# A change to a kernel

A Trainium2 kernel in Tile. Each change is traced through the code before it is run; then its result is given, and at the end why.

## The inputs

From the reference program:

~~~python
D_MODEL = 1024
BATCH = 1
SEQ = 1024
DEPTH = 1
ATT_HEADS = 8
ATT_HEAD_DIM = 64
ATT_WIDTH = ATT_HEADS * ATT_HEAD_DIM
ATT_PATTERNS = ((128, 1), (512, 4), (2048, 16))
ATT_BLOCK = 128
SSD_HEADS = 8
SSD_HEAD_DIM = 64
SSD_WIDTH = SSD_HEADS * SSD_HEAD_DIM
SSD_GROUPS = 2
SSD_STATE = 128
SSD_CHUNK = 128
SSD_CONV_CH = SSD_WIDTH + 2 * SSD_GROUPS * SSD_STATE
DT_MIN = 0.001
DT_MAX = 0.1
LRU_WIDTH = 512
LRU_BLOCKS = 8
LRU_BLOCK_W = LRU_WIDTH // LRU_BLOCKS
LRU_C = 8.0
CONV_WIDTH = 4
D_MIX = ATT_WIDTH + SSD_WIDTH + LRU_WIDTH
IN_COLS = 3 * ATT_WIDTH + SSD_WIDTH + SSD_CONV_CH + SSD_HEADS + 2 * LRU_WIDTH
D_FF = ((8 * D_MODEL + 3 * 256 - 1) // (3 * 256)) * 256
NORM_EPS = 1e-6
SSD_NORM_EPS = 1e-5
kernel_name = 'hybrid_dilated_attn_ssd_rglru_block'
~~~

The reference program's inputs, by name, type and shape:

~~~text
x: float32 [1, 1024, 1024]
norm_mix: float32 [1, 1024]
w_in: float32 [1, 1024, 4104]
ssd_conv_w: float32 [1, 4, 1024]
ssd_conv_b: float32 [1, 1024]
ssd_dt_bias: float32 [1, 8]
ssd_a_log: float32 [1, 8]
ssd_d: float32 [1, 8]
ssd_norm: float32 [1, 512]
lru_conv_w: float32 [1, 4, 512]
lru_conv_b: float32 [1, 512]
lru_wa: float32 [1, 8, 64, 64]
lru_ba: float32 [1, 512]
lru_wx: float32 [1, 8, 64, 64]
lru_bx: float32 [1, 512]
lru_lambda: float32 [1, 512]
w_out: float32 [1, 1536, 1024]
norm_ffn: float32 [1, 1024]
w_gate: float32 [1, 1024, 2816]
w_up: float32 [1, 1024, 2816]
w_down: float32 [1, 2816, 1024]
norm_final: float32 [1024]
~~~

## The kernel

This version passes the check below.

~~~python
from contextlib import ExitStack
import concourse.bass as bass
import concourse.tile as tile
from concourse import mybir
from concourse._compat import with_exitstack
F32 = mybir.dt.float32
F32R = mybir.dt.float32r
AF = mybir.ActivationFunctionType
ALU = mybir.AluOpType
AX = mybir.AxisListType
PSUM = bass.MemoryType.PSUM
DRAM = bass.MemoryType.DRAM
P = 128
S = 1024
H2 = 512
KD = 8
NH = 8
NFF = 22
PC = {}
_o = 0
for _n, _w in (("g_mix", 8), ("g_ffn", 8), ("g_fin", 8), ("scw", 32), ("scb", 8), ("lcw", 16), ("lcb", 4),
               ("lba", 4), ("lbx", 4), ("lam", 4), ("snorm", 4), ("dskip", 4), ("dtb", 8), ("alog", 8)):
    PC[_n] = (_o, _w)
    _o += _w
NPC = _o
@with_exitstack
def tile_hybrid_block(ctx: ExitStack, tc: tile.TileContext, xT, w_in, w_dt, w_out, w_gu, w_dn, lru_g, prm,
                      c_ident, c_tri, c_sel, c_last, c_alibi, outT, probe=None, stop=None):
    nc = tc.nc
    V, A, G, T = nc.vector, nc.scalar, nc.gpsimd, nc.tensor
    dma = nc.sync.dma_start
    const = ctx.enter_context(tc.tile_pool(name="const", bufs=1))
    hp = ctx.enter_context(tc.tile_pool(name="hp", bufs=16))
    ep = ctx.enter_context(tc.tile_pool(name="ep", bufs=4))
    wp = ctx.enter_context(tc.tile_pool(name="wp", bufs=2))
    sm = ctx.enter_context(tc.tile_pool(name="sm", bufs=2))
    dr = ctx.enter_context(tc.tile_pool(name="dr", bufs=1, space=DRAM))
    psm = ctx.enter_context(tc.tile_pool(name="psm", bufs=2, space=PSUM))
    pctx = ExitStack()
    ps2 = pctx.enter_context(tc.tile_pool(name="ps2", bufs=2, space=PSUM))
    ps1 = pctx.enter_context(tc.tile_pool(name="ps1", bufs=2, space=PSUM))
    def slot(pool, tag, dt=F32, bufs=None):
        return pool.tile([P, S], dt, name=tag, tag=tag, bufs=bufs)
    def ev():
        return slot(ep, "e")
    def f(ap):
        return ap.bitcast(F32)
    def sub(eng, out, a, b):
        eng.tensor_tensor(out=out, in0=a, in1=b, op=ALU.subtract)
    def mul(eng, out, a, b):
        eng.tensor_tensor(out=out, in0=a, in1=b, op=ALU.mult)
    def add(eng, out, a, b):
        eng.tensor_tensor(out=out, in0=a, in1=b, op=ALU.add)
    def act(out, in_, func, **kw):
        A.activation(out=out, in_=in_, func=func, **kw)
    def split(src, hi, lo, le=None):
        act(hi, src, AF.Copy)
        sub(le or V, lo, src, f(hi))
    wcount = [0]
    def wload(src, n=S):
        st = wp.tile([P, S], F32, name="wst", tag="wst", bufs=2)
        dma(out=st[:, :n], in_=src)
        hi = wp.tile([P, S], F32R, name="whi", tag="whi")
        lo = wp.tile([P, S], F32R, name="wlo", tag="wlo")
        wcount[0] += 1
        split(st[:, :n], hi[:, :n], lo[:, :n], G if wcount[0] % 3 == 0 else V)
        return hi, lo
    def proj_unit(ps, whi, wlo, ahi, alo, nk, half, first=True, last=True):
        sl = slice(half * H2, half * H2 + H2)
        n, tot = 0, 3 * nk
        for k in range(nk):
            ws = slice(k * P, k * P + P)
            for w, a in ((whi, ahi[k]), (whi, alo[k]), (wlo, ahi[k])):
                T.matmul(ps, lhsT=w[:, ws], rhs=a[:, sl], start=(first and n == 0), stop=(last and n == tot - 1))
                n += 1
    pr = const.tile([P, NPC], F32, name="pr")
    def pc(name, i=0, n=1, rows=slice(0, P)):
        o, w = PC[name]
        return pr[rows, o + i:o + i + n]
    ident = const.tile([P, P], F32, name="ident")
    tri = const.tile([P, P], F32, name="tri")
    elast = const.tile([P, P], F32, name="elast")
    ones = const.tile([P, P], F32, name="ones")
    rB = const.tile([P, S], F32, name="rB", tag="rB")
    V.memset(ones, 1.0)
    def rsqrt_small(out, sums, n, eps):
        w = out.shape[-1]
        v = sm.tile([P, 8], F32, name="rv", tag="rv")[:, :w]
        y = sm.tile([P, 8], F32, name="ry", tag="ry")[:, :w]
        V.tensor_scalar(out=v, in0=sums, scalar1=1.0 / n, scalar2=eps, op0=ALU.mult, op1=ALU.add)
        act(y, v, AF.Sqrt)
        V.reciprocal(out=out, in_=y)
        mul(V, y, out, out)
        mul(V, y, y, v)
        V.tensor_scalar(out=y, in0=y, scalar1=-0.5, scalar2=1.5, op0=ALU.mult, op1=ALU.add)
        mul(V, out, out, y)
    def rnorm(sums, out, n, eps, ps1, ps2):
        pn = ps1.tile([P, 8], F32, name="p1", tag="p1")
        for tb in range(8):
            T.matmul(pn[:, tb:tb + 1], lhsT=sums[:, tb * P:tb * P + P], rhs=ones[:, 0:1], start=True, stop=True)
        rn = sm.tile([P, 8], F32, name="rn", tag="rn")
        rsqrt_small(rn, pn, n, eps)
        pb = ps2.tile([P, S], F32, name="p2", tag="p2")
        for tb in range(8):
            rb = sm.tile([P, P], F32, name="rb", tag="rb")
            V.tensor_scalar(out=rb, in0=ones, scalar1=rn[:, tb:tb + 1], scalar2=None, op0=ALU.mult)
            T.matmul(pb[:, tb * P:tb * P + P], lhsT=rb, rhs=ident, start=True, stop=True)
        V.tensor_copy(out, pb)
    dma(out=pr, in_=prm)
    hhi, hlo = [], []
    with tc.tile_pool(name="np", bufs=2) as npool:
        ssum = [slot(npool, "ssum"), slot(npool, "ssum")]
        for k in range(KD):
            xt = slot(npool, "xt", bufs=4)
            dma(out=xt, in_=xT[k * P:k * P + P, :])
            if k == 0:
                dma(out=ident, in_=c_ident)
            hi, lo = slot(hp, "h", F32R), slot(hp, "h", F32R)
            act(hi, xt, AF.Copy, scale=pc("g_mix", k))
            V.scalar_tensor_tensor(out=lo, in0=xt, scalar=pc("g_mix", k), in1=f(hi), op0=ALU.mult, op1=ALU.subtract)
            hhi.append(hi)
            hlo.append(lo)
            if k < 2:
                act(ssum[k], xt, AF.Square)
            else:
                sq = slot(npool, "sq")
                act(sq, xt, AF.Square)
                add((V, G)[k % 2], ssum[k % 2], ssum[k % 2], sq)
        add(V, ssum[0], ssum[0], ssum[1])
        rnorm(ssum[0], rB, 1024.0, 1e-6, ps1, ps2)
    if probe:
        probe("rB", rB)
    dma(out=tri, in_=c_tri)
    dma(out=elast, in_=c_last)
    def in_proj(chunk, dst):
        whi, wlo = wload(w_in[chunk])
        for hf in range(2):
            ps = psm.tile([P, H2], F32, name="mm", tag="mm")
            proj_unit(ps, whi, wlo, hhi, hlo, KD, hf)
            sl = slice(hf * H2, hf * H2 + H2)
            mul(V, dst[:, sl], ps, rB[:, sl])
    def softplus_small(dst, x, shape, neg=False):
        t = [sm.tile(shape, F32, name=f"sp{i}", tag=f"sp{i}", bufs=1) for i in range(5)]
        y, d, w, w2, q = t
        act(y, x, AF.Abs)
        act(y, y, AF.Exp, scale=-1.0)
        V.tensor_scalar(out=d, in0=y, scalar1=2.0, scalar2=None, op0=ALU.add)
        V.reciprocal(out=d, in_=d)
        mul(V, w, y, d)
        mul(V, w2, w, w)
        V.tensor_scalar(out=q, in0=w2, scalar1=2.0 / 17.0, scalar2=2.0 / 15.0, op0=ALU.mult, op1=ALU.add)
        for c in (13.0, 11.0, 9.0, 7.0, 5.0, 3.0, 1.0):
            mul(V, q, q, w2)
            V.tensor_scalar(out=q, in0=q, scalar1=2.0 / c, scalar2=None, op0=ALU.add)
        mul(V, q, q, w)
        V.tensor_scalar(out=d, in0=x, scalar1=(-1.0 if neg else 1.0), scalar2=0.0, op0=ALU.mult, op1=ALU.max)
        add(V, dst, d, q)
    def conv(y, x, wname, bname, c):
        act(y, x, AF.Identity, scale=pc(wname, 4 * c + 3), bias=pc(bname, c))
        for k in range(3):
            d = 3 - k
            V.scalar_tensor_tensor(out=y[:, d:], in0=x[:, :S - d], scalar=pc(wname, 4 * c + k), in1=y[:, d:],
                                   op0=ALU.mult, op1=ALU.add)
    yspill = dr.tile([4, P, S], F32, name="yspill")
    qkv = dr.tile([12, P, S], F32, name="qkv")
    ssd_ctx = ExitStack()
    sp = ssd_ctx.enter_context(tc.tile_pool(name="sp", bufs=1))
    xs = sp.tile([P, 4, S], F32, name="xs")
    bct = sp.tile([P, 4, S], F32, name="bct")
    sel = sp.tile([40, NH * P], F32R, name="sel")
    acT = sp.tile([40, S], F32R, name="acT")
    selst = ev()
    dma(out=selst[:40, :], in_=c_sel)
    act(sel, selst[:40, :], AF.Copy)
    clam = const.tile([P, 4], F32, name="clam")
    softplus_small(clam, pc("lam", 0, 4), [P, 4], neg=True)
    V.tensor_scalar(out=clam, in0=clam, scalar1=-8.0, scalar2=None, op0=ALU.mult)
    with tc.tile_pool(name="lp", bufs=1) as lp:
        gst = ev()
        V.memset(gst, 0.0)
        gv = gst.rearrange("p (m c x) -> p m c x", m=2, c=4)
        for b in range(2):
            dma(out=gv[64 * b:64 * b + 64, :, :, 64 * b:64 * b + 64],
                in_=lru_g.rearrange("m (c b) k x -> b k m c x", b=2)[b])
        ghi, glo = slot(lp, "ghi", F32R), slot(lp, "glo", F32R)
        split(gst, ghi, glo)
        for c in range(4):
            xp = ev()
            in_proj(28 + c, xp)
            g = slot(lp, "g")
            in_proj(24 + c, g)
            xc = slot(lp, "xc", bufs=2)
            conv(xc, xp, "lcw", "lcb", c)
            xh, xl = slot(lp, "xh", F32R), slot(lp, "xl", F32R)
            split(xc, xh, xl)
            ri = []
            for m, bname in ((0, "lba"), (1, "lbx")):
                t = slot(lp, "ri", bufs=2)
                pg = ps2.tile([P, S], F32, name="p2", tag="p2")
                ws = slice((4 * m + c) * P, (4 * m + c) * P + P)
                for hf in range(2):
                    sl = slice(hf * H2, hf * H2 + H2)
                    for n, (w, a) in enumerate(((ghi, xh), (ghi, xl), (glo, xh))):
                        T.matmul(pg[:, sl], lhsT=w[:, ws], rhs=a[:, sl], start=(n == 0), stop=(n == 2))
                act(t, pg, AF.Sigmoid, bias=pc(bname, c))
                ri.append(t)
            r, i = ri
            a, a2 = slot(lp, "la"), slot(lp, "la2")
            act(a, r, AF.Exp, scale=clam[:, c:c + 1])
            act(r, r, AF.Tanh, scale=clam[:, c:c + 1])
            mul(G, i, i, xc)
            act(a2, a, AF.Square)
            V.scalar_tensor_tensor(out=a2, in0=a2, scalar=1.0, in1=r, op0=ALU.add, op1=ALU.mult)
            act(a2, a2, AF.Sqrt, scale=-1.0)
            mul(V, i, a2, i)
            V.tensor_tensor_scan(out=a2, data0=a, data1=i, initial=0.0, op0=ALU.mult, op1=ALU.add)
            act(g, g, AF.Gelu_apprx_tanh)
            mul(V, g, a2, g)
            dma(out=yspill[c], in_=g)
            if probe:
                probe(f"lru{c}", g)
    wd = ev()
    dma(out=wd[:, :64], in_=w_dt)
    wdt = const.tile([P, KD, 40], F32R, name="wdt")
    V.memset(f(wdt), 0.0)
    wdv = wd[:, :64].rearrange("p (k c) -> p k c", c=8)
    act(wdt[:, :, 0:8], wdv, AF.Copy)
    sub(V, wdt[:, :, 32:40], wdv, f(wdt[:, :, 0:8]))
    dtr = ev()[0:8, :]
    pd = ps2.tile([P, S], F32, name="p2", tag="p2")
    for hf in range(2):
        sl = slice(hf * H2, hf * H2 + H2)
        for k in range(KD):
            T.matmul(pd[0:40, sl], lhsT=wdt[:, k, :], rhs=hhi[k][:, sl], start=(k == 0), stop=(k == KD - 1))
            if k < KD - 1:
                T.matmul(pd[0:8, sl], lhsT=wdt[:, k + 1, 0:8], rhs=hlo[k + 1][:, sl], start=False, stop=False)
            if k == 0:
                T.matmul(pd[0:8, sl], lhsT=wdt[:, 0, 0:8], rhs=hlo[0][:, sl], start=False, stop=False)
    act(dtr, pd[32:40, :], AF.Copy)
    add(V, dtr, pd[0:8, :], dtr)
    mul(V, dtr, dtr, rB[0:8, :])
    pt = ps1.tile([P, 64], F32, name="p1", tag="p1")
    for c in range(8):
        T.transpose(pt[:, 8 * c:8 * c + 8], dtr[:, c * P:c * P + P], ident[0:8, 0:8])
    dt = const.tile([P, 8, NH], F32, name="dt")
    add(V, dt, pt.rearrange("p (c h) -> p c h", h=8), pc("dtb", 0, 8).unsqueeze(1).broadcast_to([P, 8, NH]))
    dtf = dt.rearrange("p c h -> p (c h)")
    softplus_small(dtf, dtf, [P, 64])
    ab = const.tile([P, 8], F32, name="ab")
    act(ab, pc("alog", 0, 8), AF.Exp)
    V.tensor_scalar(out=ab, in0=ab, scalar1=-1.0, scalar2=None, op0=ALU.mult)
    da = const.tile([P, 8, NH], F32, name="da")
    mul(V, da, dt, ab.unsqueeze(1).broadcast_to([P, 8, NH]))
    pa = ps1.tile([P, 64], F32, name="p1", tag="p1")
    T.matmul(pa, lhsT=tri, rhs=da.rearrange("p c h -> p (c h)"), start=True, stop=True)
    acs = const.tile([P, 8, NH], F32, name="acs")
    V.tensor_copy(acs.rearrange("p c h -> p (c h)"), pa)
    pl = ps1.tile([P, 64], F32, name="p1", tag="p1")
    T.matmul(pl, lhsT=elast, rhs=acs.rearrange("p c h -> p (c h)"), start=True, stop=True)
    dec = const.tile([P, 8, NH], F32, name="dec")
    cdec = const.tile([P, 8, NH], F32, name="cdec")
    act(cdec.rearrange("p c h -> p (c h)"), pl, AF.Exp)
    sub(V, dec, pl.rearrange("p (c h) -> p c h", h=8), acs)
    act(dec, dec, AF.Exp)
    pat = ps2.tile([P, S], F32, name="p2", tag="p2")
    for c in range(8):
        T.transpose(pat[0:8, c * P:c * P + P], acs[:, c, :], ident)
    V.memset(f(acT), 0.0)
    act(acT[0:8, :], pat[0:8, :], AF.Copy)
    sub(V, acT[32:40, :], pat[0:8, :], f(acT[0:8, :]))
    if probe:
        probe("dt", dt)
        probe("acs", acs)
    for c in (4, 5, 6, 7, 0, 1, 2, 3):
        xp = ev()
        in_proj(16 + c, xp)
        y = bct[:, c - 4, :] if c >= 4 else xs[:, c, :]
        conv(y, xp, "scw", "scb", c)
        act(y, y, AF.Silu)
    pctx.close()
    dsk = pc("dskip", 0, 4)
    wctx = ExitStack()
    wk = wctx.enter_context(tc.tile_pool(name="wk", bufs=2))
    psw = wctx.enter_context(tc.tile_pool(name="psw", bufs=1, space=PSUM))
    prevf, prevs = [None, None], [None, None]
    def ssd_front(c, g):
        cs = slice(c * P, c * P + P)
        hs = slice(4 * g, 4 * g + 4)
        bc = wk.tile([P, 2, 2, P], F32R, name="bc", tag="bc")
        split(bct[:, g::2, cs], bc[:, 0], bc[:, 1], G)
        pA = psw.tile([P, 512], F32, name="pA", tag="pA", bufs=2)
        for p in range(2):
            T.transpose(pA[:, p * P:p * P + P], xs[:, 2 * g + p, cs], ident)
        T.transpose(pA[:, 256:384], bct[:, g, cs], ident)
        for n, (w, a) in enumerate(((0, 0), (0, 1), (1, 0))):
            T.matmul(pA[:, 384:512], lhsT=bc[:, w, 0, :], rhs=bc[:, a, 1, :], start=(n == 0), stop=(n == 2))
        xd = wk.tile([P, 2, 4, 64], F32, name="xd", tag="xd")
        mul(V, xd[:, 0], pA[:, 0:256].rearrange("p (h d) -> p h d", h=4),
            dt[:, c, hs].unsqueeze(2).broadcast_to([P, 4, 64]))
        xds = wk.tile([P, 2, 4, 64], F32R, name="xds", tag="xds")
        split(xd[:, 0], xds[:, 0], xds[:, 1])
        gm = wk.tile([P, P], F32, name="gm", tag="gm")
        mul(V, gm, pA[:, 384:512], tri)
        xg = xs[:, 2 * g:2 * g + 2, cs]
        mul(G, xg, xg, dsk[:, 2 * g:2 * g + 2].unsqueeze(2).broadcast_to([P, 2, P]))
        prev = prevs[g]
        if c < 7:
            bt = wk.tile([P, 2, P], F32R, name="bt", tag="bt")
            split(pA[:, 256:384], bt[:, 0], bt[:, 1])
            mul(G, xd[:, 1], xd[:, 0], dec[:, c, hs].unsqueeze(2).broadcast_to([P, 4, 64]))
            xws = wk.tile([P, 2, 256], F32R, name="xws", tag="xws")
            split(xd[:, 1].rearrange("p h d -> p (h d)"), xws[:, 0], xws[:, 1], G)
            pS = psw.tile([P, 256], F32, name="pS", tag="pS")
            for n, (w, a) in enumerate(((0, 0), (0, 1), (1, 0))):
                T.matmul(pS, lhsT=bt[:, w], rhs=xws[:, a], start=(n == 0), stop=(n == 2))
            nf = wk.tile([P, 4, 64], F32, name="nf", tag="nf", bufs=4)
            psv = pS.rearrange("p (h d) -> p h d", h=4)
            if c > 0:
                mul(G, nf, prevf[g], cdec[:, c, hs].unsqueeze(2).broadcast_to([P, 4, 64]))
                add(V, nf, psv, nf)
            else:
                V.tensor_copy(nf, psv)
            prevf[g] = nf
            prevs[g] = wk.tile([P, 2, 256], F32R, name="prevs", tag="prevs", bufs=4)
            split(nf.rearrange("p h d -> p (h d)"), prevs[g][:, 0], prevs[g][:, 1], G)
        return bc, xds, gm, prev
    def ssd_back(c, g, bc, xds, gm, prev):
        cs = slice(c * P, c * P + P)
        pB = psw.tile([P, 4, P], F32, name="pB", tag="pB")
        for e in range(4):
            h = 4 * g + e
            T.matmul(pB[:, e, :], lhsT=sel[:, h * P:h * P + P], rhs=acT[:, cs], start=True, stop=True)
        mt = wk.tile([P, 4, P], F32, name="mt", tag="mt")
        for e in range(4):
            V.tensor_scalar(out=mt[:, e, :], in0=pB[:, e, :], scalar1=acs[:, c, 4 * g + e:4 * g + e + 1],
                            scalar2=0.0, op0=ALU.subtract, op1=ALU.min)
        xg = xs[:, 2 * g:2 * g + 2, cs]
        if c > 0:
            yx = wk.tile([P, 2, 2, P], F32, name="yx", tag="yx")
            for e in range(2):
                es = slice(64 * e, 64 * e + 64)
                act(yx[es, 1], pB[es].rearrange("p (a e) i -> p a e i", e=2)[:, :, e, :], AF.Exp)
            pO = psw.tile([P, 2, P], F32, name="pO", tag="pO")
            for p in range(2):
                ws = slice(p * P, p * P + P)
                for n, (w, a) in enumerate(((0, 0), (0, 1), (1, 0))):
                    T.matmul(pO[:, p, :], lhsT=prev[:, w, ws], rhs=bc[:, a, 1, :], start=(n == 0), stop=(n == 2))
            mul(V, yx[:, 0], pO, yx[:, 1])
            add(G, xg, xg, yx[:, 0])
        act(mt, mt, AF.Exp)
        mul(V, mt, mt, gm.unsqueeze(1).broadcast_to([P, 4, P]))
        mh = wk.tile([P, 4, P], F32R, name="mh", tag="mh")
        ml = wk.tile([P, 4, P], F32R, name="ml", tag="ml")
        split(mt, mh, ml)
        pY = psw.tile([64, 4, P], F32, name="pY", tag="pY")
        for e in range(4):
            for n, (w, a) in enumerate(((0, mh), (0, ml), (1, mh))):
                T.matmul(pY[:, e, :], lhsT=xds[:, w, e, :], rhs=a[:, e, :], start=(n == 0), stop=(n == 2))
        for e in range(2):
            es = slice(64 * e, 64 * e + 64)
            add(V, xg[es], pY.rearrange("p (a e) i -> p a e i", e=2)[:, :, e, :], xg[es])
    units = [(c, g) for c in range(8) for g in range(2)]
    fr = ssd_front(*units[0])
    for u, (c, g) in enumerate(units):
        nx = ssd_front(*units[u + 1]) if u + 1 < len(units) else None
        ssd_back(c, g, *fr)
        fr = nx
    wctx.close()
    if probe:
        for p in range(4):
            probe(f"ssdy{p}", xs[:, p, :])
    pctx = ExitStack()
    ps2 = pctx.enter_context(tc.tile_pool(name="ps2b", bufs=2, space=PSUM))
    ps1 = pctx.enter_context(tc.tile_pool(name="ps1b", bufs=2, space=PSUM))
    def qkv_chunk(j):
        t = ev()
        in_proj(j, t)
        if j < 8:
            dma(out=qkv[j], in_=t)
            return
        vt = ev()
        for hf in range(2):
            pv = ps1.tile([P, H2], F32, name="p1", tag="p1")
            for tb in range(4):
                o = (4 * hf + tb) * P
                T.transpose(pv[:, tb * P:tb * P + P], t[:, o:o + P], ident)
            act(vt[:, hf * H2:hf * H2 + H2], pv, AF.Copy)
        dma(out=qkv[j], in_=vt)
    for p in range(4):
        for j in (p, 4 + p, 8 + p):
            qkv_chunk(j)
    for g in range(2):
        ssq = []
        for p in (2 * g, 2 * g + 1):
            z = ev()
            in_proj(12 + p, z)
            act(z, z, AF.Silu)
            mul(G, xs[:, p, :], xs[:, p, :], z)
            act(z, xs[:, p, :], AF.Square)
            ssq.append(z)
        add(G, ssq[0], ssq[0], ssq[1])
        rg = ev()
        rnorm(ssq[0], rg, 256.0, 1e-5, ps1, ps2)
        for p in (2 * g, 2 * g + 1):
            V.scalar_tensor_tensor(out=xs[:, p, :], in0=xs[:, p, :], scalar=pc("snorm", p), in1=rg,
                                   op0=ALU.mult, op1=ALU.mult)
            if probe:
                probe(f"ssd{p}", xs[:, p, :])
    def to_y(src):
        hi, lo = slot(hp, "h", F32R), slot(hp, "h", F32R)
        split(src, hi, lo)
        return hi, lo
    yssd = [to_y(xs[:, p, :]) for p in range(4)]
    ssd_ctx.close()
    pctx.close()
    x1 = []
    for n in range(8):
        t = slot(hp, "h")
        dma(out=t, in_=xT[n * P:n * P + P, :])
        x1.append(t)
    def out_proj(m, ys, done=None):
        for nn in range(4):
            whi, wlo = wload(w_out[m, nn])
            for n in (2 * nn, 2 * nn + 1):
                o = (n % 2) * H2
                for hf in range(2):
                    ps = psm.tile([P, H2], F32, name="mm", tag="mm")
                    proj_unit(ps, whi[:, o:o + H2], wlo[:, o:o + H2], [y[0] for y in ys], [y[1] for y in ys], 4, hf)
                    sl = slice(hf * H2, hf * H2 + H2)
                    add(V, x1[n][:, sl], ps, x1[n][:, sl])
                if done:
                    done(n)
    at_ctx = ExitStack()
    ap_ = at_ctx.enter_context(tc.tile_pool(name="ap", bufs=1))
    psa = at_ctx.enter_context(tc.tile_pool(name="psa", bufs=1, space=PSUM))
    att = ap_.tile([P, 4, S], F32, name="att")
    yatt = []
    vs = [None] * 4
    def load_v(p):
        vst = slot(ap_, "ld", bufs=4)
        dma(out=vst, in_=qkv[8 + p])
        vs[p] = []
        for j in range(4):
            t = ap_.tile([P, 2, 2, P], F32R, name="vs", tag="vs", bufs=6)
            vv = vst[:, j * 256:j * 256 + 256].rearrange("p (t h d) -> p t h d", t=2, h=2)
            act(t[:, :, :, 0:64], vv, AF.Copy)
            sub(G, t[:, :, :, 64:128], vv, f(t[:, :, :, 0:64]))
            vs[p].append(t)
    def load_qk(h):
        p, es = h // 2, slice(64 * (h % 2), 64 * (h % 2) + 64)
        q, k = slot(ap_, "ld", bufs=4), slot(ap_, "ld", bufs=4)
        for t, j in ((q, p), (k, 4 + p)):
            dma(out=t[0:64, :], in_=qkv[j, es, :])
            dma(out=t[64:128, :], in_=qkv[j, es, :])
        qs, ks, kl = (slot(ap_, "qkl", F32R, bufs=4) for _ in range(3))
        act(qs, q, AF.Copy, scale=0.125)
        act(ks, k, AF.Copy)
        V.scalar_tensor_tensor(out=qs[64:128, :], in0=q[64:128, :], scalar=0.125, in1=f(qs[64:128, :]),
                               op0=ALU.mult, op1=ALU.subtract)
        sub(V, kl[0:64, :], k[0:64, :], f(ks[0:64, :]))
        tab = slot(ap_, "ld", bufs=4)
        dma(out=tab, in_=c_alibi[h])
        return qs, ks, kl, tab
    def att_scores(h, qq, qs, ks, kl, tab):
        pes = []
        for qi in range(2):
            qb = 2 * qq + qi
            nk = (qb + 1) * P
            qc = slice(qb * P, qb * P + P)
            pe = slot(ap_, "pe", bufs=4)
            mx = sm.tile([P, 5], F32, name="mx", tag="mx", bufs=6)
            last = None
            for k0 in range(0, nk, H2):
                kc = slice(k0, min(nk, k0 + H2))
                w = kc.stop - k0
                sc = psa.tile([P, H2], F32, name="sc", tag="sc", bufs=3)
                T.matmul(sc[:, :w], lhsT=qs[:, qc], rhs=ks[:, kc], start=True, stop=False)
                T.matmul(sc[:, :w], lhsT=qs[0:64, qc], rhs=kl[0:64, kc], start=False, stop=True)
                o = S - nk
                m = mx[:, 0:1] if k0 == 0 else mx[:, 4:5]
                V.tensor_tensor_reduce(out=pe[:, kc], in0=sc[:, :w], in1=tab[:, o + k0:o + kc.stop], scale=1.0,
                                       scalar=(-3.0e38 if k0 == 0 else last), op0=ALU.add, op1=ALU.max, accum_out=m)
                last = m
            V.tensor_scalar(out=mx[:, 1:2], in0=last, scalar1=-1.0, scalar2=None, op0=ALU.mult)
            act(pe[:, :nk], pe[:, :nk], AF.Exp, bias=mx[:, 1:2], accum_out=mx[:, 2:3])
            V.reciprocal(out=mx[:, 3:4], in_=mx[:, 2:3])
            mul(G, pe[:, :nk], pe[:, :nk], mx[:, 3:4].broadcast_to([P, nk]))
            pes.append(pe)
        return pes
    def att_values(h, qq, pes):
        p, hh = h // 2, h % 2
        es = slice(64 * hh, 64 * hh + 64)
        po = psa.tile([P, 256], F32, name="po", tag="po")
        nkb = 2 * qq + 2
        for k2 in range(qq + 1):
            pt = psa.tile([P, 2, 256], F32, name="pt", tag="pt", bufs=2)
            for j in range(2):
                kb = 2 * k2 + j
                for qi in range(2):
                    if kb <= 2 * qq + qi:
                        T.transpose(pt[:, j, qi * P:qi * P + P], pes[qi][:, kb * P:kb * P + P], ident)
            pth = ap_.tile([P, 2, 256], F32R, name="pth", tag="pth", bufs=4)
            ptl = ap_.tile([P, 2, 256], F32R, name="ptl", tag="ptl", bufs=4)
            if k2 < qq:
                split(pt, pth, ptl)
            else:
                split(pt[:, 0, :], pth[:, 0, :], ptl[:, 0, :])
                split(pt[:, 1, P:], pth[:, 1, P:], ptl[:, 1, P:])
            for j in range(2):
                kb = 2 * k2 + j
                q0 = P if kb == nkb - 1 else 0
                va, ph, plo = vs[p][k2][:, j, hh, :], pth[:, j, q0:], ptl[:, j, q0:]
                if kb == 0:
                    T.matmul(po, lhsT=va, rhs=ph, start=True, stop=False)
                T.matmul(po[0:64, q0:], lhsT=va[:, 0:64], rhs=plo, start=False, stop=False)
                if kb > 0:
                    T.matmul(po[:, q0:], lhsT=va, rhs=ph, start=False, stop=(kb == nkb - 1))
        ac = att[es, p, qq * 256:qq * 256 + 256]
        act(ac, po[64:128, :], AF.Copy)
        add(V, ac, po[0:64, :], ac)
    def load_lru():
        ys = []
        for c in range(4):
            t = ev()
            dma(out=t, in_=yspill[c])
            ys.append(to_y(t))
        return ys
    pend = None
    for h in range(NH):
        if h % 2 == 0:
            load_v(h // 2)
        qk = load_qk(h)
        for qq in range(4):
            pes = att_scores(h, qq, *qk)
            if pend:
                att_values(*pend)
            pend = (h, qq, pes)
        if h == 3:
            out_proj(1, yssd)
        if h == 6:
            out_proj(2, load_lru())
    att_values(*pend)
    if probe:
        for p in range(4):
            probe(f"att{p}", att[:, p, :])
    yatt = [to_y(att[:, p, :]) for p in range(4)]
    at_ctx.close()
    ps2 = ctx.enter_context(tc.tile_pool(name="ps2c", bufs=1, space=PSUM))
    ps1 = ctx.enter_context(tc.tile_pool(name="ps1c", bufs=2, space=PSUM))
    fp = ctx.enter_context(tc.tile_pool(name="fp", bufs=1))
    h2h, h2l = [None] * 8, [None] * 8
    ssum2 = slot(fp, "ssum2")
    def norm2(n):
        hi, lo = slot(fp, "h2", F32R, bufs=16), slot(fp, "h2", F32R, bufs=16)
        act(hi, x1[n], AF.Copy, scale=pc("g_ffn", n))
        V.scalar_tensor_tensor(out=lo, in0=x1[n], scalar=pc("g_ffn", n), in1=f(hi), op0=ALU.mult, op1=ALU.subtract)
        h2h[n], h2l[n] = hi, lo
        if n == 0:
            act(ssum2, x1[n], AF.Square)
        else:
            sq = ev()
            act(sq, x1[n], AF.Square)
            add(G, ssum2, ssum2, sq)
    out_proj(0, yatt, norm2)
    if probe:
        for n in range(8):
            probe(f"x1_{n}", x1[n])
    r2 = const.tile([P, S], F32, name="r2", tag="rB")
    rnorm(ssum2, r2, 1024.0, 1e-6, ps1, ps2)
    GS = 2
    for g in range(NFF // GS):
        sh, sl_ = [], []
        for j in range(GS):
            ff = g * GS + j
            ghi_, glo_ = wload(w_gu[0, ff])
            sg = ev()
            for hf in range(2):
                ps = psm.tile([P, H2], F32, name="mm", tag="mm")
                proj_unit(ps, ghi_, glo_, h2h, h2l, KD, hf)
                hs = slice(hf * H2, hf * H2 + H2)
                mul(V, sg[:, hs], ps, r2[:, hs])
            act(sg, sg, AF.Silu)
            mul(G, sg, sg, r2)
            uhi, ulo = wload(w_gu[1, ff])
            hi, lo = slot(hp, "h", F32R), slot(hp, "h", F32R)
            for hf in range(2):
                ps = psm.tile([P, H2], F32, name="mm", tag="mm")
                proj_unit(ps, uhi, ulo, h2h, h2l, KD, hf)
                hs = slice(hf * H2, hf * H2 + H2)
                mul(V, sg[:, hs], ps, sg[:, hs])
                split(sg[:, hs], hi[:, hs], lo[:, hs])
            sh.append(hi)
            sl_.append(lo)
        wds = [wload(w_dn[g * GS + j]) for j in range(GS)]
        for hf in range(2):
            hs = slice(hf * H2, hf * H2 + H2)
            for n in range(8):
                ps = psm.tile([P, H2], F32, name="mm", tag="mm")
                for j in range(GS):
                    ws = slice(n * P, n * P + P)
                    for m, (w, a) in enumerate(((wds[j][0], sh[j]), (wds[j][0], sl_[j]), (wds[j][1], sh[j]))):
                        T.matmul(ps, lhsT=w[:, ws], rhs=a[:, hs], start=(j == 0 and m == 0),
                                 stop=(j == GS - 1 and m == 2))
                add(V, x1[n][:, hs], ps, x1[n][:, hs])
    if probe:
        for n in range(8):
            probe(f"x2_{n}", x1[n])
    for hf in range(2):
        hs = slice(hf * H2, hf * H2 + H2)
        sq0 = ssum2[:, hs]
        act(sq0, x1[0][:, hs], AF.Square)
        for n in range(1, 8):
            sq = ev()[:, :H2]
            act(sq, x1[n][:, hs], AF.Square)
            add(V, sq0, sq0, sq)
        pn = ps1.tile([P, 4], F32, name="p1", tag="p1")
        for tb in range(4):
            T.matmul(pn[:, tb:tb + 1], lhsT=sq0[:, tb * P:tb * P + P], rhs=ones[:, 0:1], start=True, stop=True)
        rn = sm.tile([P, 8], F32, name="rn", tag="rn")
        rsqrt_small(rn[:, :4], pn, 1024.0, 1e-6)
        pb = ps1.tile([P, H2], F32, name="p1", tag="p1")
        for tb in range(4):
            rb = sm.tile([P, P], F32, name="rb", tag="rb")
            V.tensor_scalar(out=rb, in0=ones, scalar1=rn[:, tb:tb + 1], scalar2=None, op0=ALU.mult)
            T.matmul(pb[:, tb * P:tb * P + P], lhsT=rb, rhs=ident, start=True, stop=True)
        for n in range(8):
            V.scalar_tensor_tensor(out=x1[n][:, hs], in0=x1[n][:, hs], scalar=pc("g_fin", n), in1=pb,
                                   op0=ALU.mult, op1=ALU.mult)
            dma(out=outT[n * P:n * P + P, hs], in_=x1[n][:, hs])
def _constants():
    import numpy as np
    ident = np.eye(P, dtype=np.float32)
    tri = np.triu(np.ones((P, P), np.float32))
    last = np.zeros((P, P), np.float32)
    last[P - 1, :] = 1.0
    sel = np.zeros((40, NH, P), np.float32)
    for h in range(NH):
        sel[h, h, :] = 1.0
        sel[32 + h, h, :] = 1.0
    d = np.arange(P)[:, None] + 7 * P - np.arange(S)[None, :]
    mult = ((d >= 0) & (d <= 128)).astype(np.int64) + ((d >= 0) & (d % 4 == 0) & (d <= 512)) \
        + ((d >= 0) & (d % 16 == 0) & (d <= 2048))
    ln = np.log(np.maximum(mult, 1).astype(np.float64))
    slopes = 2.0 ** (-8.0 * np.arange(1, NH + 1) / NH)
    alibi = np.where(mult[None] > 0, -slopes[:, None, None] * d[None] + ln[None], -1.0e30).astype(np.float32)
    return {"c_ident": ident, "c_tri": tri, "c_sel": sel.reshape(40, NH * P), "c_last": last, "c_alibi": alibi}
def _lay_out(i):
    import numpy as np
    a = {k: np.asarray(v) for k, v in i.items()}
    w_in = a["w_in"][0]
    cols = np.concatenate([np.arange(0, 3072), np.arange(3080, 4104)])
    w_main = w_in[:, cols].reshape(KD, P, 32, P).transpose(2, 1, 0, 3).reshape(32, P, S)
    w_dt = w_in[:, 3072:3080].reshape(KD, P, 8).transpose(1, 0, 2).reshape(P, 64)
    w_out = a["w_out"][0].reshape(3, 4, P, 4, 2, P).transpose(0, 3, 2, 4, 1, 5).reshape(3, 4, P, S)
    w_gu = np.stack([a[n][0].reshape(KD, P, NFF, P).transpose(2, 1, 0, 3).reshape(NFF, P, S)
                     for n in ("w_gate", "w_up")])
    w_dn = a["w_down"][0].reshape(NFF, P, S)
    lru_g = np.stack([a["lru_wa"][0], a["lru_wx"][0]])
    prm = np.zeros((P, NPC), np.float32)
    def put(name, v):
        o, w = PC[name]
        prm[:, o:o + w] = v
    def chan(v):
        return v.reshape(-1, P).T
    put("g_mix", chan(a["norm_mix"][0]))
    put("g_ffn", chan(a["norm_ffn"][0]))
    put("g_fin", chan(a["norm_final"]))
    put("scw", a["ssd_conv_w"][0].reshape(4, 8, P).transpose(2, 1, 0).reshape(P, 32))
    put("scb", chan(a["ssd_conv_b"][0]))
    put("lcw", a["lru_conv_w"][0].reshape(4, 4, P).transpose(2, 1, 0).reshape(P, 16))
    put("lcb", chan(a["lru_conv_b"][0]))
    put("lba", chan(a["lru_ba"][0]))
    put("lbx", chan(a["lru_bx"][0]))
    put("lam", chan(a["lru_lambda"][0]))
    put("snorm", chan(a["ssd_norm"][0]))
    put("dskip", chan(np.repeat(a["ssd_d"][0], 64)))
    put("dtb", np.broadcast_to(a["ssd_dt_bias"][0], (P, 8)))
    put("alog", np.broadcast_to(a["ssd_a_log"][0], (P, 8)))
    arrays = {"xT": a["x"][0].T, "w_in": w_main, "w_dt": w_dt, "w_out": w_out, "w_gu": w_gu, "w_dn": w_dn,
              "lru_g": lru_g, "prm": prm}
    arrays.update(_constants())
    return {k: np.ascontiguousarray(v) for k, v in arrays.items()}
def kernel(**inputs):
    import numpy as np
    import concourse.bacc as bacc
    from concourse.bass_utils import run_bass_kernel_spmd
    arrays = _lay_out(inputs)
    nc = bacc.Bacc("TRN2", target_bir_lowering=False, num_devices=1)
    args = [nc.dram_tensor(k, v.shape, mybir.dt.from_np(v.dtype), kind="ExternalInput").ap()
            for k, v in arrays.items()]
    args.append(nc.dram_tensor("outT", (S, S), F32, kind="ExternalOutput").ap())
    with tile.TileContext(nc) as tc:
        tile_hybrid_block(tc, *args)
    r = run_bass_kernel_spmd(nc, [arrays], core_ids=[0])
    return np.ascontiguousarray(r.results[0]["outT"].T)[None]
~~~

## The check

Each version is built for the chip and then run in the instruction-level simulator with its race detector on. The run must end, and the outputs must be finite and agree with the reference within bounds. A version can fail by a data race, a semaphore race, a deadlock, NaN or inf, wrong values, a read of memory that it has not written, or a refusal by the build. The simulator fills memory that was never written with NaN and refuses most reads of bytes that still belong to an earlier tile. Tile gives a tile its slot at its first write; tiles of one tag take their slots in the order in which the code first writes them, while other ready work may be reordered; a deadlock over slots is found when the kernel is built. The race detector takes semaphore waits and drains, with what follows from them, as order. Queue order serves between TensorE's matmuls and transposes, except in the row-tile case below; on another engine it does not order a compute instruction's write after an earlier compute instruction's read, whatever the distance. It also counts as data races, when nothing orders them, two engines on one PSUM bank and 32-partition quadrant, reads included; two matmuls from different row tiles of one tiling mode into one bank and quadrant; and two Pool instructions in which different Q7 cores both read or both write the same 16 partitions, the cores being counted from each operand's start partition. A wait on an engine's compute instruction covers its earlier compute instructions. Most reads of SBUF or PSUM bytes last written under another tensor's name are refused, padding included.

## Change 1, to the kernel above

~~~diff
--- before.py
+++ after.py
@@ -56,14 +56,12 @@
     def split(src, hi, lo, le=None):
         act(hi, src, AF.Copy)
         sub(le or V, lo, src, f(hi))
-    wcount = [0]
-    def wload(src, n=S):
+    def wload(src, pool=None, le=None):
         st = wp.tile([P, S], F32, name="wst", tag="wst", bufs=2)
-        dma(out=st[:, :n], in_=src)
-        hi = wp.tile([P, S], F32R, name="whi", tag="whi")
-        lo = wp.tile([P, S], F32R, name="wlo", tag="wlo")
-        wcount[0] += 1
-        split(st[:, :n], hi[:, :n], lo[:, :n], G if wcount[0] % 3 == 0 else V)
+        dma(out=st, in_=src)
+        hi = (pool or wp).tile([P, S], F32R, name="whi", tag="whi")
+        lo = (pool or wp).tile([P, S], F32R, name="wlo", tag="wlo")
+        split(st, hi, lo, le or V)
         return hi, lo
     def proj_unit(ps, whi, wlo, ahi, alo, nk, half, first=True, last=True):
         sl = slice(half * H2, half * H2 + H2)
@@ -83,6 +81,7 @@
     ones = const.tile([P, P], F32, name="ones")
     rB = const.tile([P, S], F32, name="rB", tag="rB")
     V.memset(ones, 1.0)
+    eps = const.tile([P, 1], F32, name="eps")
     def rsqrt_small(out, sums, n, eps):
         w = out.shape[-1]
         v = sm.tile([P, 8], F32, name="rv", tag="rv")[:, :w]
@@ -107,6 +106,7 @@
             T.matmul(pb[:, tb * P:tb * P + P], lhsT=rb, rhs=ident, start=True, stop=True)
         V.tensor_copy(out, pb)
     dma(out=pr, in_=prm)
+    act(eps, ones[:, 0:1], AF.Sqrt)
     hhi, hlo = [], []
     with tc.tile_pool(name="np", bufs=2) as npool:
         ssum = [slot(npool, "ssum"), slot(npool, "ssum")]
@@ -114,9 +114,10 @@
             xt = slot(npool, "xt", bufs=4)
             dma(out=xt, in_=xT[k * P:k * P + P, :])
             if k == 0:
+                w0 = wload(w_in[28])
                 dma(out=ident, in_=c_ident)
             hi, lo = slot(hp, "h", F32R), slot(hp, "h", F32R)
-            act(hi, xt, AF.Copy, scale=pc("g_mix", k))
+            V.tensor_scalar(out=hi, in0=xt, scalar1=pc("g_mix", k), scalar2=None, op0=ALU.mult)
             V.scalar_tensor_tensor(out=lo, in0=xt, scalar=pc("g_mix", k), in1=f(hi), op0=ALU.mult, op1=ALU.subtract)
             hhi.append(hi)
             hlo.append(lo)
@@ -130,10 +131,13 @@
         rnorm(ssum[0], rB, 1024.0, 1e-6, ps1, ps2)
     if probe:
         probe("rB", rB)
-    dma(out=tri, in_=c_tri)
-    dma(out=elast, in_=c_last)
-    def in_proj(chunk, dst):
-        whi, wlo = wload(w_in[chunk])
+    def in_proj(chunk, dst, w=None, ps=None, le=None):
+        whi, wlo = w or wload(w_in[chunk], le=le)
+        if ps is not None:
+            for hf in range(2):
+                proj_unit(ps[:, hf * H2:hf * H2 + H2], whi, wlo, hhi, hlo, KD, hf)
+            mul(V, dst, ps, rB)
+            return
         for hf in range(2):
             ps = psm.tile([P, H2], F32, name="mm", tag="mm")
             proj_unit(ps, whi, wlo, hhi, hlo, KD, hf)
@@ -169,15 +173,15 @@
     bct = sp.tile([P, 4, S], F32, name="bct")
     sel = sp.tile([40, NH * P], F32R, name="sel")
     acT = sp.tile([40, S], F32R, name="acT")
-    selst = ev()
-    dma(out=selst[:40, :], in_=c_sel)
-    act(sel, selst[:40, :], AF.Copy)
     clam = const.tile([P, 4], F32, name="clam")
     softplus_small(clam, pc("lam", 0, 4), [P, 4], neg=True)
     V.tensor_scalar(out=clam, in0=clam, scalar1=-8.0, scalar2=None, op0=ALU.mult)
     with tc.tile_pool(name="lp", bufs=1) as lp:
+        xp0, g0 = ev(), slot(lp, "g", bufs=2)
+        in_proj(28, xp0, w=w0, ps=ps2.tile([P, S], F32, name="p2", tag="p2"))
+        in_proj(24, g0, ps=ps2.tile([P, S], F32, name="p2", tag="p2"))
         gst = ev()
-        V.memset(gst, 0.0)
+        G.memset(gst, 0.0)
         gv = gst.rearrange("p (m c x) -> p m c x", m=2, c=4)
         for b in range(2):
             dma(out=gv[64 * b:64 * b + 64, :, :, 64 * b:64 * b + 64],
@@ -185,10 +189,12 @@
         ghi, glo = slot(lp, "ghi", F32R), slot(lp, "glo", F32R)
         split(gst, ghi, glo)
         for c in range(4):
-            xp = ev()
-            in_proj(28 + c, xp)
-            g = slot(lp, "g")
-            in_proj(24 + c, g)
+            if c == 0:
+                xp, g = xp0, g0
+            else:
+                xp, g = ev(), slot(lp, "g", bufs=2)
+                in_proj(28 + c, xp)
+                in_proj(24 + c, g)
             xc = slot(lp, "xc", bufs=2)
             conv(xc, xp, "lcw", "lcb", c)
             xh, xl = slot(lp, "xh", F32R), slot(lp, "xl", F32R)
@@ -219,6 +225,11 @@
             dma(out=yspill[c], in_=g)
             if probe:
                 probe(f"lru{c}", g)
+    dma(out=tri, in_=c_tri)
+    dma(out=elast, in_=c_last)
+    selst = ev()
+    dma(out=selst[:40, :], in_=c_sel)
+    act(sel, selst[:40, :], AF.Copy)
     wd = ev()
     dma(out=wd[:, :64], in_=w_dt)
     wdt = const.tile([P, KD, 40], F32R, name="wdt")
@@ -386,9 +397,11 @@
                 T.transpose(pv[:, tb * P:tb * P + P], t[:, o:o + P], ident)
             act(vt[:, hf * H2:hf * H2 + H2], pv, AF.Copy)
         dma(out=qkv[j], in_=vt)
-    for p in range(4):
+    def qkv_pair(p):
         for j in (p, 4 + p, 8 + p):
             qkv_chunk(j)
+    qkv_pair(0)
+    qkv_pair(1)
     for g in range(2):
         ssq = []
         for p in (2 * g, 2 * g + 1):
@@ -399,7 +412,7 @@
             act(z, xs[:, p, :], AF.Square)
             ssq.append(z)
         add(G, ssq[0], ssq[0], ssq[1])
-        rg = ev()
+        rg = slot(sp, "rg")
         rnorm(ssq[0], rg, 256.0, 1e-5, ps1, ps2)
         for p in (2 * g, 2 * g + 1):
             V.scalar_tensor_tensor(out=xs[:, p, :], in0=xs[:, p, :], scalar=pc("snorm", p), in1=rg,
@@ -411,6 +424,8 @@
         split(src, hi, lo)
         return hi, lo
     yssd = [to_y(xs[:, p, :]) for p in range(4)]
+    qkv_pair(2)
+    qkv_pair(3)
     ssd_ctx.close()
     pctx.close()
     x1 = []
@@ -420,7 +435,7 @@
         x1.append(t)
     def out_proj(m, ys, done=None):
         for nn in range(4):
-            whi, wlo = wload(w_out[m, nn])
+            whi, wlo = wload(w_out[m, nn], le=G)
             for n in (2 * nn, 2 * nn + 1):
                 o = (n % 2) * H2
                 for hf in range(2):
@@ -453,11 +468,10 @@
             dma(out=t[0:64, :], in_=qkv[j, es, :])
             dma(out=t[64:128, :], in_=qkv[j, es, :])
         qs, ks, kl = (slot(ap_, "qkl", F32R, bufs=4) for _ in range(3))
-        act(qs, q, AF.Copy, scale=0.125)
+        act(qs, q, AF.Copy)
         act(ks, k, AF.Copy)
-        V.scalar_tensor_tensor(out=qs[64:128, :], in0=q[64:128, :], scalar=0.125, in1=f(qs[64:128, :]),
-                               op0=ALU.mult, op1=ALU.subtract)
-        sub(V, kl[0:64, :], k[0:64, :], f(ks[0:64, :]))
+        sub(G, qs[64:128, :], q[64:128, :], f(qs[64:128, :]))
+        sub(G, kl[0:64, :], k[0:64, :], f(ks[0:64, :]))
         tab = slot(ap_, "ld", bufs=4)
         dma(out=tab, in_=c_alibi[h])
         return qs, ks, kl, tab
@@ -478,7 +492,7 @@
                 T.matmul(sc[:, :w], lhsT=qs[0:64, qc], rhs=kl[0:64, kc], start=False, stop=True)
                 o = S - nk
                 m = mx[:, 0:1] if k0 == 0 else mx[:, 4:5]
-                V.tensor_tensor_reduce(out=pe[:, kc], in0=sc[:, :w], in1=tab[:, o + k0:o + kc.stop], scale=1.0,
+                V.tensor_tensor_reduce(out=pe[:, kc], in0=sc[:, :w], in1=tab[:, o + k0:o + kc.stop], scale=0.125,
                                        scalar=(-3.0e38 if k0 == 0 else last), op0=ALU.add, op1=ALU.max, accum_out=m)
                 last = m
             V.tensor_scalar(out=mx[:, 1:2], in0=last, scalar1=-1.0, scalar2=None, op0=ALU.mult)
@@ -567,66 +581,73 @@
             probe(f"x1_{n}", x1[n])
     r2 = const.tile([P, S], F32, name="r2", tag="rB")
     rnorm(ssum2, r2, 1024.0, 1e-6, ps1, ps2)
-    GS = 2
-    for g in range(NFF // GS):
-        sh, sl_ = [], []
-        for j in range(GS):
-            ff = g * GS + j
-            ghi_, glo_ = wload(w_gu[0, ff])
-            sg = ev()
-            for hf in range(2):
-                ps = psm.tile([P, H2], F32, name="mm", tag="mm")
-                proj_unit(ps, ghi_, glo_, h2h, h2l, KD, hf)
-                hs = slice(hf * H2, hf * H2 + H2)
-                mul(V, sg[:, hs], ps, r2[:, hs])
-            act(sg, sg, AF.Silu)
-            mul(G, sg, sg, r2)
-            uhi, ulo = wload(w_gu[1, ff])
-            hi, lo = slot(hp, "h", F32R), slot(hp, "h", F32R)
-            for hf in range(2):
-                ps = psm.tile([P, H2], F32, name="mm", tag="mm")
-                proj_unit(ps, uhi, ulo, h2h, h2l, KD, hf)
-                hs = slice(hf * H2, hf * H2 + H2)
-                mul(V, sg[:, hs], ps, sg[:, hs])
-                split(sg[:, hs], hi[:, hs], lo[:, hs])
-            sh.append(hi)
-            sl_.append(lo)
-        wds = [wload(w_dn[g * GS + j]) for j in range(GS)]
+    psd = ctx.enter_context(tc.tile_pool(name="psd", bufs=2, space=PSUM))
+    def gate_up(ff):
+        ghi_, glo_ = wload(w_gu[0, ff])
+        sg = ev()
         for hf in range(2):
+            ps = psm.tile([P, H2], F32, name="mm", tag="mm")
+            proj_unit(ps, ghi_, glo_, h2h, h2l, KD, hf)
             hs = slice(hf * H2, hf * H2 + H2)
+            mul(V, sg[:, hs], ps, r2[:, hs])
+        act(sg, sg, AF.Silu)
+        mul(G, sg, sg, r2)
+        uhi, ulo = wload(w_gu[1, ff])
+        hi, lo = slot(hp, "h", F32R), slot(hp, "h", F32R)
+        for hf in range(2):
+            ps = psm.tile([P, H2], F32, name="mm", tag="mm")
+            proj_unit(ps, uhi, ulo, h2h, h2l, KD, hf)
+            hs = slice(hf * H2, hf * H2 + H2)
+            mul(V, sg[:, hs], ps, sg[:, hs])
+            split(sg[:, hs], hi[:, hs], lo[:, hs])
+        return hi, lo
+    def down(ffs, ss, halves=((0, H2), (H2, H2))):
+        wds = [wload(w_dn[ff], pool=fp, le=G) for ff in ffs]
+        for o, w in halves:
+            hs = slice(o, o + w)
             for n in range(8):
-                ps = psm.tile([P, H2], F32, name="mm", tag="mm")
-                for j in range(GS):
-                    ws = slice(n * P, n * P + P)
-                    for m, (w, a) in enumerate(((wds[j][0], sh[j]), (wds[j][0], sl_[j]), (wds[j][1], sh[j]))):
-                        T.matmul(ps, lhsT=w[:, ws], rhs=a[:, hs], start=(j == 0 and m == 0),
-                                 stop=(j == GS - 1 and m == 2))
+                ws = slice(n * P, n * P + P)
+                ps = psd.tile([P, H2], F32, name="dn", tag="dn")[:, :w]
+                for j in range(len(ffs)):
+                    for m, (wt, a) in enumerate(((wds[j][0], ss[j][0]), (wds[j][0], ss[j][1]), (wds[j][1], ss[j][0]))):
+                        T.matmul(ps, lhsT=wt[:, ws], rhs=a[:, hs], start=(j == 0 and m == 0),
+                                 stop=(j == len(ffs) - 1 and m == 2))
                 add(V, x1[n][:, hs], ps, x1[n][:, hs])
-    if probe:
-        for n in range(8):
-            probe(f"x2_{n}", x1[n])
-    for hf in range(2):
-        hs = slice(hf * H2, hf * H2 + H2)
+            if len(halves) > 2:
+                final(o, w)
+    def final(o, w):
+        hs = slice(o, o + w)
         sq0 = ssum2[:, hs]
         act(sq0, x1[0][:, hs], AF.Square)
         for n in range(1, 8):
-            sq = ev()[:, :H2]
+            sq = ev()[:, :w]
             act(sq, x1[n][:, hs], AF.Square)
             add(V, sq0, sq0, sq)
+        nb = w // P
         pn = ps1.tile([P, 4], F32, name="p1", tag="p1")
-        for tb in range(4):
+        for tb in range(nb):
             T.matmul(pn[:, tb:tb + 1], lhsT=sq0[:, tb * P:tb * P + P], rhs=ones[:, 0:1], start=True, stop=True)
         rn = sm.tile([P, 8], F32, name="rn", tag="rn")
-        rsqrt_small(rn[:, :4], pn, 1024.0, 1e-6)
+        rsqrt_small(rn[:, :nb], pn[:, :nb], 1024.0, 1e-6)
         pb = ps1.tile([P, H2], F32, name="p1", tag="p1")
-        for tb in range(4):
+        for tb in range(nb):
             rb = sm.tile([P, P], F32, name="rb", tag="rb")
             V.tensor_scalar(out=rb, in0=ones, scalar1=rn[:, tb:tb + 1], scalar2=None, op0=ALU.mult)
             T.matmul(pb[:, tb * P:tb * P + P], lhsT=rb, rhs=ident, start=True, stop=True)
         for n in range(8):
-            V.scalar_tensor_tensor(out=x1[n][:, hs], in0=x1[n][:, hs], scalar=pc("g_fin", n), in1=pb,
+            V.scalar_tensor_tensor(out=x1[n][:, hs], in0=x1[n][:, hs], scalar=pc("g_fin", n), in1=pb[:, :w],
                                    op0=ALU.mult, op1=ALU.mult)
             dma(out=outT[n * P:n * P + P, hs], in_=x1[n][:, hs])
+    GS = 2
+    pend = None
+    for g in range(NFF // GS):
+        ss = []
+        for j in range(GS):
+            ss.append(gate_up(g * GS + j))
+            if j == 0 and pend:
+                down(*pend)
+        pend = (range(g * GS, g * GS + GS), ss)
+    down(*pend, halves=((0, H2), (H2, 256), (H2 + 256, 256)))
 def _constants():
     import numpy as np
     ident = np.eye(P, dtype=np.float32)
@@ -642,7 +663,7 @@
         + ((d >= 0) & (d % 16 == 0) & (d <= 2048))
     ln = np.log(np.maximum(mult, 1).astype(np.float64))
     slopes = 2.0 ** (-8.0 * np.arange(1, NH + 1) / NH)
-    alibi = np.where(mult[None] > 0, -slopes[:, None, None] * d[None] + ln[None], -1.0e30).astype(np.float32)
+    alibi = np.where(mult[None] > 0, 8.0 * (-slopes[:, None, None] * d[None] + ln[None]), -1.0e30).astype(np.float32)
     return {"c_ident": ident, "c_tri": tri, "c_sel": sel.reshape(40, NH * P), "c_last": last, "c_alibi": alibi}
 def _lay_out(i):
     import numpy as np
~~~

### Trace

1. The diff in order.
- `wload`: drops `n` and `wcount`; `pool` may replace `wp` for tags `whi`/`wlo`; `le` picks the subtract engine.
- `eps` [P,1] in `const`, written by an early Sqrt.
- Norm loop: early `w0 = wload(w_in[28])`; `hi` now written by V.
- `in_proj`: optional `w`, and a two-bank `ps`.
- Loads of `tri`, `elast` and `selst` move below the LRU loop.
- LRU c=0 hoisted into `ps2` tiles; `g` gets bufs=2; `gst` memset moves to G.
- `qkv_pair`: pairs 2 and 3 move behind `yssd`; `rg` moves from `ep` to `sp`.
- `out_proj` subtracts on G. `load_qk` subtracts on G, unscaled; `scale=0.125` and the alibi times 8.
- FFN: pool `psd`, `gate_up`, `down` one group behind, `final` called inside `down`, weights of `down` from `fp`.

2. SBUF in the LRU phase, in bytes.
- `const`: pr 120*4=480, four 512s =2048, rB 4096, wdt 1280, five 256s =1280, and eps, clam, ab 32 each =96: 9280.
- hp 65536, ep 16384, wp 24576.
- `sm`: rv, ry, rn 192, rb 1024, sp0..4 1280, mx 192: 2688.
- Base 118464. `sp` with rg is 45056; `lp` is twelve 4096s =49152. Total 212672.

The Trainium skill (SBUF) gives about 208 KiB usable, 212992 bytes. Attention comes to 118464+94208 = 212672 too, against 212640 for the passing code. Both totals leave only a small margin.

3. PSUM. First phase: psm 2 banks, ps2 two tiles of 2 banks, ps1 2: eight. Last phase: psm 2, ps2c 2, ps1c 2, psd 2: eight. It fits exactly.

4. `eps`: `ones` is written by `V.memset` just before the Sqrt, so no unwritten byte is read; the inner parameter `eps` of `rsqrt_small` shadows the name harmlessly. `V.tensor_scalar(out=hi...)` writes all of hi before `f(hi)` is read.

5. Do the moved constants still precede their readers? `tri` is first read in `pa`, `elast` in `pl`, `sel` in `ssd_back`; all follow the new places. `ident` is still loaded at k=0, before the first `rnorm`.

6. Hoisted LRU c=0: two `p2` tiles take the two slots, and `mul(V, dst, ps, rB)` frees each. Each half of `ps` is one bank with its own start, so no group shares a bank. `xp0` and `gst` take two of four `e` slots. `w0` holds one of two `whi` slots until its matmuls; chunk 24 takes the other. This closes.

7. Does `yssd` before `qkv_pair(2)` lock the `h` slots? hhi and hlo hold all 16. `to_y` needs slots freed only by the last in_proj, pair 3's. But pairs 2 and 3 need only wp, psm, `e`, p1 and DRAM, none held by `yssd`, so that ready work can go ahead. `rg` no longer occupies an `e` slot while its readers finish. No cycle is shown here.

8. Attention arithmetic: `(sc + 8*alibi) * 0.125` equals the old sum, given that scale multiplies the op0 result; powers of two are exact. Masked entries become about -1.25e29, and exp gives 0. The new G subtracts touch only SBUF, which is legal for Pool.

9. New Pool partitions: `sub(G, qs[64:128, :], ...)` counts cores 0-3 on partitions 64-127, while `load_v`'s full-height G subtracts put cores 4-7 there. For head 0 the qs subtract waits on the DMA of q and on ACT's `act(qs, q, ...)`, neither of which waits on the preceding G subtract of `vs`. Under the check's rule on Q7 cores this may be an unordered pair; whether the builder adds a wait is not printed. It stays a possible race, met only when a built program runs.

10. FFN `h` slots: x1 holds 8. `gate_up(0)` and `gate_up(1)` take 4, and `gate_up(2)` makes 14 in use; `down` of group 0 then runs, and `gate_up(3)` makes at most 16. Later groups take what that `down` releases. No cycle here.

11. `down` weights: `wds = [wload(w_dn[ff], pool=fp, le=G) for ff in ffs]`. How many slots do `whi` and `wlo` have there? `wload` writes `(pool or wp).tile([P, S], F32R, name="whi", tag="whi")` with no `bufs`, so the pool's default rules. `wp` has bufs=2, but the pool is `fp = ctx.enter_context(tc.tile_pool(name="fp", bufs=1))`. One slot each. (`h2` names bufs=16 itself; `whi` names none.)

12. First call, `down(range(0,2), ss)`: ff=0 writes the sole `whi` and `wlo` slots. ff=1 needs the same slots, so its first write, `act(hi, src, AF.Copy)`, must wait for the release of `wds[0]`. That release waits for every matmul that reads `wds[0]`: three for each n in 0..7 and both halves, 48 in all.

13. Can all 48 run before `wds[1]` is written? n=0 opens a `dn` tile with j=0, but its group ends only at j=1, m=2, which reads `wds[1]`. The following `add(V, x1[n]...)` releases the tile. `psd` has bufs=2, so even with reordering only n=0 and n=1 can open. At n=2 the j=0 matmul needs a `dn` slot, which needs the add of n=0, which needs `wds[1]`, which needs the release of `wds[0]`, which needs that n=2 matmul. The cycle is closed and no reordering of ready work breaks it.

14. Does a middle or last trip differ? Every call passes two ffs, the last with three pieces of the columns, so each would meet the same cycle; the first already stops. The old code kept both weights in `wp`, with two slots, so the passing kernel had no such cycle.

15. `final` uses ps1 tiles `pn` and `pb` and slices `[:, :nb]` consistently; widths 512, 256, 256 cover columns 0-1023. Nothing precedes the cycle there.

16. Weighing: step 9 is a possible race. Steps 11 to 13 are certain on every schedule, and a slot cycle is found while the kernel is built, before the race detector runs. Space fits by step 2. The forecast is a deadlock over `whi`/`wlo` in `fp`.

Verdict before the run: it deadlocks (chance of passing: 3 in 100).

### Result

The version deadlocked.

~~~text
DeadlockException: Deadlock detected!
Tile whi_7278 (needed by I-7280, InstActivation from kernel.py::55) is waiting for a slot of tag 'whi' (without tag= or offset=, a tile's tag is its name) of pool 'fp' (bufs=1); all of that tag's slots are held by whi_7272.
Tile dn_7298 (needed by I-7299, InstMatmult from kernel.py::613) is waiting for a slot of tag 'dn' (without tag= or offset=, a tile's tag is its name) of pool 'psd' (bufs=2); all of that tag's slots are held by dn_7282, dn_7290.
Tile wst_7666 (needed by I-7667, InstDMACopy from kernel.py::61) is waiting for a slot of tag 'wst' (without tag= or offset=, a tile's tag is its name) of pool 'wp' (bufs=2); all of that tag's slots are held by wst_7276, wst_7660.
Tile h_7602 (needed by I-7630, InstActivation from kernel.py::55) is waiting for a slot of tag 'h' (without tag= or offset=, a tile's tag is its name) of pool 'hp' (bufs=16); all of that tag's slots are held by h_3861, h_3863, h_3865, h_3867, h_3869, h_3871, h_3873, h_3875, h_6962, h_6963, h_7087, h_7088, h_7212, h_7213, h_7477, h_7478.
If the tiles on a line above must be live at the same time, raise bufs= for their tag or give some of them another tag.
  line 713, in kernel: with tile.TileContext(nc) as tc:
~~~

## Trying a fix

Steps 11 to 13 found this. `whi_7278`, the second weight of `down`, waits for the one `whi` slot of `fp`, held by `whi_7272`; `dn_7282` and `dn_7290` hold both `dn` slots. A repair must give both `whi` and `wlo` two slots.

~~~diff
--- before.py
+++ after.py
@@ -60,6 +60,6 @@
         st = wp.tile([P, S], F32, name="wst", tag="wst", bufs=2)
         dma(out=st, in_=src)
-        hi = (pool or wp).tile([P, S], F32R, name="whi", tag="whi")
-        lo = (pool or wp).tile([P, S], F32R, name="wlo", tag="wlo")
+        hi = (pool or wp).tile([P, S], F32R, name="whi", tag="whi", bufs=2)
+        lo = (pool or wp).tile([P, S], F32R, name="wlo", tag="wlo", bufs=2)
         split(st, hi, lo, le or V)
         return hi, lo
~~~

Both weights of a `down` call can now be live, so its first `dn` groups can end and free their slots; the waits on `wst` and `h` should clear with them. `fp` grows to 65536 + 4096 + 16384 = 86016 bytes, which over the base of 118464 makes 204480, under the about 208 KiB usable. `wp` is unchanged. The main remaining risk is step 9's possible Pool race, which the stopped build never put to the detector. Chance of passing: 69 in 100.

The patched version passed the check.

The run confirms that the second slot of each tag cures the deadlock, and that nothing behind it fails the check; the patched version was not run on a chip. The patch undoes nothing of the change. It gives up 8192 bytes per partition in `fp`. The `bufs=2` is redundant for `wp`, so a `bufs` argument of `wload` that only `down` sets would also have been a place to mend (not run). Two slots are not the only repair, as "must" above has it: with one slot each, ending the groups of one weight before the next weight is loaded would break the cycle too (not run).

## Why change 1 failed

The deciding rule is that a tile without `bufs` takes its pool's default, so a helper's slot count changes with the pool it is given. It comes from the code's `bufs=` values and the message's advice to raise them. Before the change `wp`, opened with `bufs=2`, protected the same two-weight loop. Raising `whi` alone would leave the same one-slot cycle on `wlo` (not run).

On a chip. The build stops while the instructions are being ordered, so no program exists and nothing reaches a chip.

The trace in hindsight. Steps 11 to 13 decided it, and they hold.

The totals of step 2 (118464 and 212672 bytes), the eight banks of step 3 and the `h` counts of step 10 recount as written.

Steps 7 and 9 left doubts open. The patched version keeps the order of `yssd` and `qkv_pair(2)`, and the G subtracts in `load_qk`, and passed with the race detector on. So the possible race of step 9 was not reported there, and the `h` slots did not deadlock. Step 8 assumed that `scale` multiplies the op0 result, which that pass supports.

To carry over. When a helper's tile moves to another pool and relies on that pool's default `bufs`, count how many of its tiles the caller keeps alive at once, and check whether the accumulation groups open between them can finish with the slots of the output tag.
